# A change to a kernel

A Trainium2 kernel in Tile for eight cores. Each change is traced through the code before it is run; then its result is given, and at the end why.

## The inputs

From the reference program:

~~~python
D_MODEL = 1024
BATCH = 1
SEQ = 2048
DEPTH = 1
GLA_HEADS = 4
GLA_DK = 64
GLA_DV = 128
GLA_KEY_W = GLA_HEADS * GLA_DK
GLA_VAL_W = GLA_HEADS * GLA_DV
GLA_GATE_RANK = 16
GLA_GATE_NORMALIZER = 16.0
GLA_CHUNK = 64
POOL_GROUPS = 4
POOL_WINDOWS = (2, 4, 8, 16)
POOL_W = D_MODEL // 2
POOL_GW = POOL_W // POOL_GROUPS
IN_WIDTHS = (GLA_KEY_W, GLA_KEY_W, GLA_VAL_W, GLA_VAL_W, GLA_GATE_RANK, POOL_W, D_MODEL, D_MODEL)
D_IN = sum(IN_WIDTHS)
N_GROUPS = 4
EXPERTS_PER_GROUP = 8
N_EXPERTS = N_GROUPS * EXPERTS_PER_GROUP
TOP_K_IN_GROUP = 2
D_EXPERT = 256
MOE_BLOCK = 128
NORM_EPS = 1e-6
kernel_name = "hybrid_gla_pool_hmoe_block"
_drawn_inputs = setup_float32
def setup_float32(seed: int = 0) -> dict:
    key = jax.random.key(0)
    ks = jax.random.split(key, 24)
    L, D = DEPTH, D_MODEL
    nrm = lambda k, shape, s: jax.random.normal(k, shape, jnp.float32) * s
    return {
        "x": nrm(ks[0], (BATCH, SEQ, D), 1.0),
        "norm1_g": 1.0 + nrm(ks[1], (L, D), 0.05),
        "w_in": nrm(ks[2], (L, D, D_IN), D ** -0.5),
        "w_alpha_up": nrm(ks[3], (L, GLA_GATE_RANK, GLA_KEY_W), GLA_GATE_RANK ** -0.5),
        "b_alpha": nrm(ks[4], (L, GLA_KEY_W), 0.1),
        "gla_norm_g": 1.0 + nrm(ks[5], (L, GLA_VAL_W), 0.05),
        "w_gla_branch": nrm(ks[6], (L, GLA_VAL_W, D), GLA_VAL_W ** -0.5),
        "pool_w": nrm(ks[7], (L, POOL_GROUPS, POOL_GW, POOL_GW), POOL_GW ** -0.5),
        "pool_scale": 1.0 + nrm(ks[8], (L, POOL_W), 0.05),
        "w_pool_branch": nrm(ks[9], (L, POOL_W, D), POOL_W ** -0.5),
        "w_out": nrm(ks[10], (L, D, D), D ** -0.5),
        "norm2_g": 1.0 + nrm(ks[11], (L, D), 0.05),
        "w_router_group": nrm(ks[12], (L, D, N_GROUPS), D ** -0.5),
        "b_router_group": nrm(ks[13], (L, N_GROUPS), 0.01),
        "w_router_expert": nrm(ks[14], (L, N_GROUPS, D, EXPERTS_PER_GROUP), D ** -0.5),
        "b_router_expert": nrm(ks[15], (L, N_GROUPS, EXPERTS_PER_GROUP), 0.01),
        "w_exp_gate": nrm(ks[16], (L, N_EXPERTS, D, D_EXPERT), D ** -0.5),
        "w_exp_up": nrm(ks[17], (L, N_EXPERTS, D, D_EXPERT), D ** -0.5),
        "w_exp_down": nrm(ks[18], (L, N_EXPERTS, D_EXPERT, D), D_EXPERT ** -0.5),
        "norm_f_g": 1.0 + nrm(ks[19], (D,), 0.05),
    }
def setup_float32(seed=0):
    import zlib
    import numpy as np
    out = dict(_drawn_inputs(seed))
    spreads = {}
    factors = {'b_router_group': 6.509, 'b_router_expert': 4.598}
    for name, (base, spread) in spreads.items():
        noise = np.random.default_rng([zlib.crc32(name.encode()), seed]).standard_normal(out[name].shape)
        drawn = base * np.exp(spread * noise) if base else spread * noise
        out[name] = __import__('jax').numpy.asarray(drawn.astype(out[name].dtype))
    for name, factor in factors.items():
        out[name] = (out[name] * factor).astype(out[name].dtype)
    return out
def setup_inputs():
    return {k: jnp.asarray(v).astype(jnp.bfloat16) for k, v in setup_float32(0).items()}
~~~

## The kernel

This version passes the check below. Parts that the changes do not touch are left out, as marked.

~~~python
import numpy as np
import ml_dtypes
import concourse.bass as bass
from concourse import mybir
from concourse.libnrt import PhysicalAddress, get_dma_mask_from_physical, logical_to_physical_core_id
BF = mybir.dt.bfloat16
F32 = mybir.dt.float32
U32 = mybir.dt.uint32
ACT = mybir.ActivationFunctionType
ALU = mybir.AluOpType
AX = mybir.AxisListType
T = 256
HALO = 16
D = 1024
EPS = 1e-6
CAP = 32
HC, AT = 16, 10
SLOTS, TS = 2 * HC, 2 * AT
GROUPS = [list(range(8))]
AXES = ("core_a", "core_b", "hbm")
CQ, CK, CV, CR, CA, CU, CGG, CGP = 0, 256, 512, 1024, 1536, 1552, 2064, 3088
LNEXP, EXPTANH, SILU = "natural_log_exp_and_others", "exp_and_others", "silu_and_others"
def input_shard_spec():
    return {
        "x": (None, AXES, None),
    }
def _const_table():
    p = np.arange(128)
    ident = np.eye(128)
    causal = ((p[:, None] // 64) == (p[None, :] // 64)) & (p[:, None] <= p[None, :])
    tri = p[:, None] < p[None, :]
    ones = np.ones((128, 128))
    row = lambda a: np.broadcast_to(a.reshape(1, -1), (128, a.size))
    t = np.concatenate([ident, causal, tri, ones, ones / 128.0, row(np.arange(1, 33)), row(np.arange(32)),
                        row(np.arange(32) // 8), row(2 * np.arange(AT)[None] + np.arange(2)[:, None] + 1),
                        row(TS - 2 * np.arange(AT)[None] - np.arange(2)[:, None])], axis=1)
    return np.ascontiguousarray(t.astype(ml_dtypes.bfloat16))
C_ID, C_CAUSAL, C_TRI, C_ONES, C_MEAN, C_IOTA1, C_IOTA0, C_GIOTA, C_SLOT, C_END = 0, 128, 256, 384, 512, 640, 672, 704, 736, 736 + 2 * TS
def _core_table():
    rows = []
    for pid in range(8):
# ... lines 42 to 46 left out
        add = np.where(np.arange(8) < pid, 0.0, -1e30)
        sel = (np.arange(8) == pid - 1) * 1.0
        corr = np.ones((4, 16))
        if pid == 0:
            for g, w in enumerate((2, 4, 8, 16)):
# ... lines 52 to 55 left out
K_M, K_ADD, K_SEL, K_CORR, K_END = 0, 64, 72, 80, 144
V_G1, V_BAL, V_GNG, V_PSC, V_G2, V_END = 0, 8, 10, 14, 18, 26
V_SPLIT = 10
class _Pinned:
    def __init__(self, tc, eng):
        self._tc, self._eng = tc, eng
    def __getattr__(self, name):
        f = getattr(self._eng, name)
        return lambda *a, **k: self._tc.keep_in_program_order(f(*a, **k))
def kernel(tc, ins, outs):
    nc = tc.nc
    v, g, sy = nc.vector, nc.gpsimd, nc.sync
    s, pe, gp = _Pinned(tc, nc.scalar), _Pinned(tc, nc.tensor), _Pinned(tc, nc.gpsimd)
    vp = _Pinned(tc, v)
    out = outs[0]
# ... lines 71 to 73 left out
    with ExitStack() as st:
        P = st.enter_context(tc.sbuf_pool(name="persist", bufs=1))
        BIG = st.enter_context(tc.sbuf_pool(name="big", bufs=1))
        PS = st.enter_context(tc.tile_pool(name="ps", bufs=8, space=bass.MemoryType.PSUM))
        def ps(dtype=F32, n=512):
            return PS.tile([128, n], dtype, name="ps", tag="ps")
        w_in = BIG.tile([128, 8, 4112], BF, name="w_in", offset=0)
        OB = 65792
        wgla = BIG.tile([128, 4, 1024], BF, name="wgla", offset=OB)
        wpool = BIG.tile([128, 4, 1024], BF, name="wpool", offset=OB + 8192)
        wout = BIG.tile([128, 8, 1024], BF, name="wout", offset=OB + 16384)
        cbf = P.tile([128, C_END], BF, name="cbf")
        kst = P.tile([128, K_END], F32, name="kst")
        xt = P.tile([128, 2, D], BF, name="xt")
        gfb = P.tile([128, D], BF, name="gfb")
        g2b = P.tile([128, D], BF, name="g2b")
        vrow = P.tile([V_SPLIT, 128], BF, name="vrow")
        vrow2 = P.tile([V_END - V_SPLIT, 128], BF, name="vrow2")
        vec = P.tile([128, V_END], F32, name="vec")
        wal = P.tile([16, 256], BF, name="wal")
        plw = P.tile([128, 4, 128], BF, name="plw")
        wrb = P.tile([128, 8, 36], BF, name="wrb")
        brb = P.tile([128, 36], BF, name="brb")
        mT = P.tile([128, 8, T], BF, name="mT")
        PA_cm = tc.sbuf_pool(name="pa", bufs=1)
        PA = PA_cm.__enter__()
        hT = PA.tile([128, 8, T], BF, name="hT")
        sg = PA.tile([128, 8, T], BF, name="sg")
        sp = PA.tile([128, 8, T], BF, name="sp")
        srecv = PA.tile([128, 8, 322], F32, name="srecv")
        win = ins["w_in"][0].rearrange("(k p) c -> p k c", p=128)
        x3d = ins["x"][0].rearrange("(i p) d -> i p d", p=128)
        def vload(q, tile_, nm, o, n):
            q.dma_start(out=tile_[o:o + n, :], in_=ins[nm][0].rearrange("(k p) -> k p", p=128))
# ... lines 108 to 126 left out
        def late_loads(after):
            first = sy.dma_start(out=plw[:], in_=ins["pool_w"][0].rearrange("g c d -> c g d"))
            tc.add_manual_dep(first.ins, after.ins.name, mybir.DependencyInfo(mybir.DependencyClass.Sync, mybir.DependencyReason.DATA),
                              reason="exchange first")
            sy.dma_start(out=wpool[:], in_=ins["w_pool_branch"][0].rearrange("(k p) c -> p k c", p=128))
            sy.dma_start(out=wgla[:], in_=ins["w_gla_branch"][0].rearrange("(k p) c -> p k c", p=128))
            sy.dma_start(out=wout[:], in_=ins["w_out"][0].rearrange("(k p) c -> p k c", p=128))
            for gi in range(4):
                sy.dma_start(out=wrb[:, :, 8 * gi:8 * gi + 8],
                             in_=ins["w_router_expert"][0, gi].rearrange("(k p) e -> p k e", p=128))
            sy.dma_start(out=wrb[:, :, 32:36], in_=ins["w_router_group"][0].rearrange("(k p) e -> p k e", p=128))
            sy.dma_start(out=brb[:, 0:32],
                         in_=ins["b_router_expert"][0].rearrange("(o g) e -> o (g e)", o=1).broadcast_to([128, 32]))
            sy.dma_start(out=brb[:, 32:36], in_=ins["b_router_group"][0:1, :].broadcast_to([128, 4]))
            sy.dma_start(out=g2b[:], in_=ins["norm2_g"][0:1, :].broadcast_to([128, D]))
            sy.dma_start(out=gfb[:], in_=ins["norm_f_g"].rearrange("(o d) -> o d", o=1).broadcast_to([128, D]))
        ident = cbf[:, C_ID:C_ID + 128]
        causal = cbf[:, C_CAUSAL:C_CAUSAL + 128]
        tri = cbf[:, C_TRI:C_TRI + 128]
        ones = cbf[:, C_ONES:C_ONES + 128]
        mean = cbf[:, C_MEAN:C_MEAN + 128]
        iota1 = cbf[:, C_IOTA1:C_IOTA1 + 32]
# ... lines 149 to 152 left out
        epsb = P.tile([128, 1], F32, name="epsb")
        reset = PA.tile([128, T], F32, name="reset")
# ... lines 155 to 157 left out
        qpad = PA.tile([128, 2, 2, T], BF, name="qpad")
        kpad = PA.tile([128, 4, 256], BF, name="kpad")
        g.memset(qpad[64:128, :, 0, :], 0.0)
        g.memset(qpad[0:64, :, 1, :], 0.0)
        g.memset(kpad[:], 0.0)
        def rstd_from(dst, ss, n):
            s.activation(dst, ss, ACT.Ln, scale=1.0 / n, bias=epsb[:dst.shape[0]])
            s.activation(dst, dst, ACT.Exp, scale=-0.5)
        wsrc = P.tile([128, 128], BF, name="wsrc")
        v.memset(wsrc[:], 1.0)
        def keep_warm(n):
            pw = ps()
            for _ in range(n):
                pe.matmul(pw[:].rearrange("p (r f) -> p r f", r=4), lhsT=wsrc[:],
                          rhs=wsrc[:].unsqueeze(1).broadcast_to([128, 4, 128]), start=True, stop=True)
        keep_warm(9)
        s.preload_act_table_set(LNEXP)
        h0 = PA.tile([128, 2, D], BF, name="h0", tag="h0")
        junk = PA.tile([128, 2, D], BF, name="junk", tag="junk")
        ss1 = PA.tile([128, 2, 2], F32, name="ss1")
        rs1 = PA.tile([128, 2], F32, name="rs1")
# ... lines 179 to 184 left out
        pvec = ps(BF, 1024)
        pe.transpose(pvec[:, 0:V_SPLIT], vrow[:], ident[:V_SPLIT, :V_SPLIT])
        vp.tensor_tensor(rs1[:, 1:2], ss1[:, 1, 0:1], ss1[:, 1, 1:2], op=ALU.add)
        for i in range(2):
# ... lines 189 to 192 left out
        for i in range(2):
            keep_warm(2)
            for q in range(4):
                pt = ps(BF, 1024)
                for k in range(2):
                    pe.transpose(pt[:, k * 128:(k + 1) * 128], h0[:, i, (2 * q + k) * 128:(2 * q + k + 1) * 128], ident)
                cols = slice(i * 128, (i + 1) * 128)
                if (i, q) in ((0, 1), (0, 3), (1, 1)):
                    for k in range(2):
                        s.activation(hT[:, 2 * q + k, cols], pt[:, k * 128:(k + 1) * 128], ACT.Copy, scale=vc(V_G1 + 2 * q + k))
                else:
                    vp.tensor_tensor(hT[:, 2 * q:2 * q + 2, cols], pt[:, 0:256].rearrange("p (k t) -> p k t", k=2),
                                     vec[:, V_G1 + 2 * q:V_G1 + 2 * q + 2].unsqueeze(2).broadcast_to([128, 2, 128]), op=ALU.mult)
        def proj(dst, col, m=128):
            for k in range(8):
                pe.matmul(dst, lhsT=w_in[:, k, col:col + m], rhs=hT[:, k, :], start=k == 0, stop=k == 7)
        pal = ps()
        proj(pal[:16, 0:T], CA, m=16)
        alow = PA.tile([16, T], BF, name="alow")
# ... lines 212 to 215 left out
        for hp in range(2):
            pe.matmul(pz[:, hp * T:(hp + 1) * T], lhsT=wal[:, hp * 128:(hp + 1) * 128], rhs=alow[:], start=True, stop=True)
        proj(pk[:, T:2 * T], CK + 128)
        za = PA.tile([128, 2, T], F32, name="za", tag="f2k", bufs=5)
        zm = PA.tile([128, 2, T], F32, name="zm", tag="f2k", bufs=5)
        for hp in range(2):
# ... lines 222 to 226 left out
        bc = PA.tile([128, 2, T], F32, name="bc", tag="f2k", bufs=5)
        for hp in range(2):
            v.tensor_tensor_scan(bc[:, hp, :], reset[:], zm[:, hp, :], 0.0, op0=ALU.mult, op1=ALU.add)
        eb = PA.tile([128, 2, T], F32, name="eb", tag="f2k", bufs=5)
        enb = PA.tile([128, 2, T], F32, name="enb", tag="f2k", bufs=5)
        s.activation(enb[:], bc[:], ACT.Exp, scale=-1.0 / 16)
        s.activation(eb[:], bc[:], ACT.Exp, scale=1.0 / 16)
        dec = PA.tile([128, 2, 4], F32, name="dec")
        v.tensor_copy(dec[:], eb[:, :, 63::64])
        kdec = PA.tile([128, 2, T], BF, name="kdec")
        kend = PA.tile([128, 2, T], BF, name="kend")
        pq = ps()
        for hp in range(2):
            proj(pq[:, hp * T:(hp + 1) * T], CQ + hp * 128)
        v.tensor_tensor(kdec[:], pk[:].rearrange("p (h t) -> p h t", h=2), enb[:], op=ALU.mult)
        for hp in range(2):
            v.tensor_tensor(kend[:, hp, :].rearrange("p (n t) -> p n t", n=4),
                            kdec[:, hp, :].rearrange("p (n t) -> p n t", n=4),
                            dec[:, hp, :].unsqueeze(2).broadcast_to([128, 4, 64]), op=ALU.mult)
        pq3 = pq[:].rearrange("p (h t) -> p h t", h=2)
        vt = PA.tile([128, 2, 512], BF, name="vt")
        for i in range(2):
# ... lines 249 to 252 left out
        N = HALO + T
        uu = PA.tile([128, 4, N], F32, name="uu")
        for a in range(2):
            pu = ps()
            for b in range(2):
                proj(pu[:, b * T:(b + 1) * T], CU + (2 * a + b) * 128)
            s.copy(uu[:, 2 * a:2 * a + 2, HALO:], pu[:].rearrange("p (b t) -> p b t", b=2))
        pvec = ps(BF, 1024)
        nv = V_END - V_SPLIT
        pe.transpose(pvec[:, 0:nv], vrow2[:], ident[:nv, :nv])
        s.copy(vec[:, V_SPLIT:], pvec[:, 0:nv])
        for i in range(2):
            pt = ps(BF, 1024)
            for hp in range(2):
                pe.transpose(pt[:, hp * 128:(hp + 1) * 128], kend[:, hp, i * 128:(i + 1) * 128], ident)
            s.copy(kpad[0:64, 2 * i, :], pt[0:64, 0:256])
            v.tensor_copy(kpad[64:128, 2 * i + 1, :], pt[64:128, 0:256])
        inc = PA.tile([128, 4, 2, 128], F32, name="inc")
        for n in range(4):
            pi = ps()
            for hp in range(2):
                pe.matmul(pi[:, hp * 256:(hp + 1) * 256], lhsT=kpad[:, n, hp * 128:(hp + 1) * 128],
                          rhs=vt[:, n // 2, hp * 256:(hp + 1) * 256], start=True, stop=True)
            pi3 = pi[:].rearrange("p (h x) -> p h x", h=2)
            s.copy(inc[0:64, n], pi3[0:64, :, 0:128])
            v.tensor_copy(inc[64:128, n], pi3[64:128, :, 128:256])
        spay = PA.tile([128, 322], F32, name="spay")
        t2 = PA.tile([128, 2, 128], F32, name="t2")
        t3 = PA.tile([128, 2, 128], F32, name="t3")
        g.tensor_copy(spay[:, 258:322].rearrange("p (a t) -> p a t", a=4), uu[:, :, T:N])
        v.tensor_reduce(spay[:, 256:258], bc[:, :, 63::64], axis=AX.X, op=ALU.add)
        for hp in range(2):
            v.scalar_tensor_tensor(t2[:, hp], inc[:, 0, hp], dec[:, hp, 1:2], inc[:, 1, hp], op0=ALU.mult, op1=ALU.add)
            v.scalar_tensor_tensor(t3[:, hp], t2[:, hp], dec[:, hp, 2:3], inc[:, 2, hp], op0=ALU.mult, op1=ALU.add)
            last = v.scalar_tensor_tensor(spay[:, hp * 128:(hp + 1) * 128], t3[:, hp], dec[:, hp, 3:4], inc[:, 3, hp],
                                          op0=ALU.mult, op1=ALU.add)
        with tc.collective(replica_groups=GROUPS, shared_outs=[srecv[:]], sems=1) as cc:
            n_ = cc.remote_dma_broadcast_einops(srecv[:], spay[:], remote_sem=cc.sems[0], repeat="R p f -> S p R f")
            cc.wait_inc(cc.sems[0], n_, acquire=[srecv[:]])
        late_loads(last)
        for c in range(2):
            a, b = 64 * c, 64 * c + 64
            v.scalar_tensor_tensor(qpad[a:b, :, c, :], pq3[a:b], 0.125, eb[a:b], op0=ALU.mult, op1=ALU.mult)
        dcum = PA.tile([128, 2, 4], F32, name="dcum")
        v.tensor_tensor(dcum[:, :, 2:3], dec[:, :, 0:1], dec[:, :, 1:2], op=ALU.mult)
        v.tensor_tensor(dcum[:, :, 3:4], dcum[:, :, 2:3], dec[:, :, 2:3], op=ALU.mult)
        scT = PA.tile([128, 2, 2, 2, 128], BF, name="scT")
        for i in range(2):
            for hp in range(2):
                psx = ps()
                pe.matmul(psx[:, 0:256].rearrange("p (c t) -> p c t", c=2), lhsT=kdec[:, hp, i * 128:(i + 1) * 128],
                          rhs=qpad[:, hp, :, i * 128:(i + 1) * 128], start=True, stop=True)
                v.tensor_tensor(scT[:, i, hp], psx[:, 0:256].rearrange("p (c t) -> p c t", c=2),
                                causal.unsqueeze(1).broadcast_to([128, 2, 128]), op=ALU.mult)
        s.preload_act_table_set(EXPTANH)
        rr = PA.tile([128, 4, T], BF, name="rr")
        th = PA.tile([128, 4, T], F32, name="th", tag="th")
        for a in range(2):
            pr = ps()
            for b in range(2):
                proj(pr[:, b * T:(b + 1) * T], CR + (2 * a + b) * 128)
            pr3 = pr[:].rearrange("p (b t) -> p b t", b=2)
            s.activation(th[:, 2 * a:2 * a + 2], pr3, ACT.Tanh, scale=0.5)
            v.scalar_tensor_tensor(rr[:, 2 * a:2 * a + 2], th[:, 2 * a:2 * a + 2], 1.0, pr3, op0=ALU.add, op1=ALU.mult)
        def gate(col, dst, a):
            pg = ps()
            for b in range(2):
                proj(pg[:, b * T:(b + 1) * T], col + (2 * a + b) * 128)
            s.activation(dst[:, 2 * a:2 * a + 2], pg[:].rearrange("p (b t) -> p b t", b=2), ACT.Tanh, scale=0.5)
        gate(CGG, sg, 0)
        gate(CGG, sg, 1)
        hsel = PA.tile([128, 8, 64], F32, name="hsel", tag="f2k", bufs=5)
# ... lines 325 to 329 left out
        sA = PA.tile([128, 4, N], F32, name="sA")
        g.tensor_tensor(sA[:, :, 1:N], uu[:, :, 1:N], uu[:, :, 0:N - 1], op=ALU.add)
        lw3 = PA.tile([128, 2, 8, 8], F32, name="lw3")
        lw = PA.tile([128, 2, 8], F32, name="lw")
        for hp in range(2):
# ... lines 335 to 339 left out
        S0 = PA.tile([128, 2, 128], F32, name="S0")
        Sb = PA.tile([128, 4, 2, 128], BF, name="Sb")
        for c in range(7):
            for hp in range(2):
                f = slice(hp * 128, hp * 128 + 128)
                if c == 0:
                    vp.tensor_scalar(S0[:, hp], srecv[:, 0, f], lw[:, hp, 0:1], None, op0=ALU.mult)
                else:
                    vp.scalar_tensor_tensor(S0[:, hp], srecv[:, c, f], lw[:, hp, c:c + 1], S0[:, hp], op0=ALU.mult, op1=ALU.add)
        for hp in range(2):
# ... lines 350 to 357 left out
        sB = PA.tile([128, 3, N], F32, name="sB")
        dT = PA.tile([128, 4, T], BF, name="dT")
        def window(gi, src, w):
            g.tensor_tensor(src[:, HALO:2 * HALO], src[:, HALO:2 * HALO], kst[:, K_CORR + 16 * gi:K_CORR + 16 * gi + 16], op=ALU.mult)
            vp.scalar_tensor_tensor(dT[:, gi], src[:, HALO:N], 1.0 / w, uu[:, gi, HALO:N], op0=ALU.mult, op1=ALU.subtract)
# ... lines 363 to 365 left out
        oT = PA.tile([128, 4, T], BF, name="oT")
        o2 = PA.tile([128, 4, T], BF, name="o2", tag="junk")
        on = PA.tile([128, 4, T], F32, name="on", tag="th")
        ro = PA.tile([128, 4, T], F32, name="ro", tag="h0")
        pms = []
        for hp in range(2):
            po = ps()
            po3 = po[:].rearrange("p (c t) -> p c t", c=2)
            first = True
            for i in range(2):
                for c in range(2):
                    h = 2 * hp + c
                    pe.matmul(po3[:, c, i * 128:(i + 1) * 128], lhsT=vt[:, i, h * 128:(h + 1) * 128],
                              rhs=scT[:, i, hp, c, :], start=first, stop=False, skip_group_check=True)
                    first = False
            for n in range(4):
                pe.matmul(po3[:, :, n * 64:(n + 1) * 64], lhsT=Sb[:, n, hp], rhs=qpad[:, hp, :, n * 64:(n + 1) * 64],
                          start=False, stop=n == 3, skip_group_check=True)
            hs = slice(2 * hp, 2 * hp + 2)
            s.activation(o2[:, hs], po3, ACT.Square)
            for c in range(2):
# ... lines 387 to 391 left out
        mix = PA.tile([128, 4, T], BF, name="mix")
        gate(CGP, sp, 2)
        gate(CGP, sp, 3)
        for a in range(2):
            pm = ps()
            for b in range(2):
                gi = 2 * a + b
                pe.matmul(pm[:, b * T:(b + 1) * T], lhsT=plw[:, gi, :], rhs=dT[:, gi, :], start=True, stop=True)
            v.tensor_tensor(mix[:, 2 * a:2 * a + 2], pm[:].rearrange("p (b t) -> p b t", b=2),
                            vec[:, V_PSC + 2 * a:V_PSC + 2 * a + 2].unsqueeze(2).broadcast_to([128, 2, T]), op=ALU.mult)
        for hp in range(2):
            pm_ = ps()
            pe.matmul(pm_[:], lhsT=mean, rhs=o2[:, 2 * hp:2 * hp + 2].rearrange("p c t -> p (c t)"), start=True, stop=True)
            pms.append(pm_)
        s.preload_act_table_set(LNEXP)
        for hp in range(2):
            hs = slice(2 * hp, 2 * hp + 2)
            s.activation(ro[:, hs], pms[hp][:].rearrange("p (c t) -> p c t", c=2), ACT.Ln, bias=epsb[:])
            s.activation(ro[:, hs], ro[:, hs], ACT.Exp, scale=-0.5)
            v.scalar_tensor_tensor(oT[:, hs], on[:, hs], 0.5, ro[:, hs], op0=ALU.mult, op1=ALU.mult)
        m1 = PA.tile([128, 8, T], F32, name="m1")
        for a in range(4):
            pyp = ps()
            for b in range(2):
                d0 = (2 * a + b) * 128
                for k in range(4):
                    pe.matmul(pyp[:, b * T:(b + 1) * T], lhsT=wpool[:, k, d0:d0 + 128], rhs=mix[:, k, :], start=k == 0, stop=k == 3)
            ds = slice(2 * a, 2 * a + 2)
            v.scalar_tensor_tensor(m1[:, ds], sp[:, ds], 1.0, pyp[:].rearrange("p (b t) -> p b t", b=2), op0=ALU.add, op1=ALU.mult)
        for a in range(4):
            pyg = ps()
            for b in range(2):
                d0 = (2 * a + b) * 128
                for k in range(4):
                    pe.matmul(pyg[:, b * T:(b + 1) * T], lhsT=wgla[:, k, d0:d0 + 128], rhs=oT[:, k, :], start=k == 0, stop=k == 3)
            ds = slice(2 * a, 2 * a + 2)
            m2 = PA.tile([128, 2, T], F32, name="m2", tag="f2k", bufs=5)
            v.scalar_tensor_tensor(m2[:], sg[:, ds], 1.0, pyg[:].rearrange("p (b t) -> p b t", b=2), op0=ALU.add, op1=ALU.mult)
# ... lines 430 to 432 left out
        PC = st.enter_context(tc.sbuf_pool(name="pc", bufs=1, reuse_waits="tile"))
        def expert_load(dst, nm, e):
            return sy.dma_start(out=dst, in_=ins[nm][0][bass.ds(e, 1)].rearrange("o (k p) f -> p (o k) f", p=128))
        wg, wu, wd = [], [], []
        for j in range(4):
            o = j * 12288
            wg.append(BIG.tile([128, 8, 256], BF, name=f"wg{j}", offset=o))
            wu.append(BIG.tile([128, 8, 256], BF, name=f"wu{j}", offset=o + 4096))
            wd.append(BIG.tile([128, 2, 1024], BF, name=f"wd{j}", offset=o + 8192))
            for nm, dst in (("w_exp_gate", wg[j][:]), ("w_exp_up", wu[j][:]), ("w_exp_down", wd[j][:])):
                expert_load(dst, nm, pid * 4 + j)
        yr = BIG.tile([128, 4, 2, D], BF, name="yr", offset=49152)
        recv = BIG.tile([128, 4, 8, 256], BF, name="recv", offset=OB)
        yb = BIG.tile([128, 4, 2, D], BF, name="yb", offset=OB + 16384)
        R = lambda name, shape, dt=F32: PC.tile([128] + shape, dt, name=name)
        x2 = R("x2", [2, D])
        h2b = PC.tile([128, 2, D], BF, name="h2b", tag="h2b")
        xg = PC.tile([128, 2, D], BF, name="xg", tag="s23")
        x2T = PC.tile([128, 2, 2, 8, 128], BF, name="x2T", tag="x2T")
        xhl = PC.tile([128, 2, 2, D], BF, name="xhl", tag="xhl")
        jk2 = R("jk2", [D], BF)
        rs2 = R("rs2", [2])
        L = R("L", [2, 40])
# ... lines 456 to 461 left out
        NP = 4
# ... lines 463 to 465 left out
        def outproj(i, q):
            o, n = pieces[i][q]
            px = ps()
            for k in range(8):
                pe.matmul(px[:, 0:n], lhsT=mT[:, k, i * 128:(i + 1) * 128], rhs=wout[:, k, o:o + n], start=k == 0, stop=k == 7)
            f = slice(o, o + n)
            vp.scalar_tensor_tensor(xhl[:, i, 0, f], px[:, 0:n], 0.5, xt[:, i, f], op0=ALU.mult, op1=ALU.add)
            vp.scalar_tensor_tensor(x2[:, i, f], px[:, 0:n], 0.5, xt[:, i, f], op0=ALU.mult, op1=ALU.add)
            (vp if (i, q) in ((1, 1), (1, 2)) else g).tensor_tensor(xhl[:, i, 1, f], x2[:, i, f], xhl[:, i, 0, f], op=ALU.subtract)
            g.tensor_tensor(xg[:, i, f], x2[:, i, f], g2b[:, f], op=ALU.mult)
        def square2(i, q):
            f = slice(pieces[i][q][0], sum(pieces[i][q]))
            s.activation(jk2[:, f], x2[:, i, f], ACT.Square, accum_out=ss2[:, i, q:q + 1])
        def trans(i, q, hl):
            o, n = pieces[i][q]
            k0, kn = o // 128, n // 128
            pt = ps(BF, 1024)
            for kk in range(kn):
                pe.transpose(pt[:, kk * 128:(kk + 1) * 128], xhl[:, i, hl, (k0 + kk) * 128:(k0 + kk + 1) * 128], ident)
            (vp.tensor_copy if hl else s.copy)(x2T[:, i, hl, k0:k0 + kn], pt[:, 0:n].rearrange("p (k t) -> p k t", k=kn))
        def raw_logits(i, q, hl):
            if i not in plog:
                plog[i] = ps()
            o, n = pieces[i][q]
            for k in range(o // 128, (o + n) // 128):
                for wq in ((0,) if hl else (0, 1)):
                    pe.matmul(plog[i][:, 0:36], lhsT=x2T[:, i, hl, k], rhs=wrh[:, wq, k], start=(k, hl, wq) == (0, 0, 0),
                              stop=(k, hl) == (7, 1), skip_group_check=True)
        part = R("part", [2, NP])
        def partial2(i, q):
            if q == 0:
                vp.tensor_scalar(part[:, i, 0:1], ss2[:, i, 0:1], 1.0 / D, EPS, op0=ALU.mult, op1=ALU.add)
            else:
                vp.scalar_tensor_tensor(part[:, i, q:q + 1], ss2[:, i, q:q + 1], 1.0 / D, part[:, i, q - 1:q], op0=ALU.mult, op1=ALU.add)
        def rstd2(i):
            n = len(pieces[i])
            s.activation(rs2[:, i:i + 1], ss2[:, i, n - 1:n], ACT.Ln, scale=1.0 / D, bias=part[:, i, n - 2:n - 1])
            s.activation(rs2[:, i:i + 1], rs2[:, i:i + 1], ACT.Exp, scale=-0.5)
        def norm2(i):
            s.activation(h2b[:, i], xg[:, i], ACT.Copy, scale=rs2[:, i:i + 1])
        mx, mi = R("mx", [2, 2, 8]), R("mi", [2, 2, 8], U32)
        pen, em = R("pen", [2, 32]), R("em", [2, 32])
        M12, M, W = R("M12", [2, 2, 32], BF), R("M", [2, 32], BF), R("W", [2, 32])
# ... lines 509 to 511 left out
        Q = R("Q", [2, 32], BF)
        def choose(i):
            yield vp.scalar_tensor_tensor(L[:, i, 0:36], plog[i][:, 0:36], rs2[:, i:i + 1], br[:], op0=ALU.mult, op1=ALU.add)
            yield vp.max(mx[:, i, 0], L[:, i, 32:40])
            yield vp.max_index(mi[:, i, 0], mx[:, i, 0], L[:, i, 32:40])
            yield vp.tensor_tensor(pen[:, i], giu[:], mi[:, i, 0, 0:1].broadcast_to([128, 32]), op=ALU.not_equal)
            yield vp.scalar_tensor_tensor(em[:, i], pen[:, i], -1e30, L[:, i, 0:32], op0=ALU.mult, op1=ALU.add)
            yield vp.max(mx[:, i, 1], em[:, i])
            yield vp.max_index(mi[:, i, 1], mx[:, i, 1], em[:, i])
            yield vp.tensor_tensor(M12[:, i], iou[:].unsqueeze(1).broadcast_to([128, 2, 32]),
                                   mi[:, i, 1, 0:2].unsqueeze(2).broadcast_to([128, 2, 32]), op=ALU.is_equal)
            yield vp.tensor_tensor(M[:, i], M12[:, i, 0], M12[:, i, 1], op=ALU.add)
        def run(*seqs):
            for seq in seqs:
                for _ in seq:
                    pass
        pos = ps()
        pp, pn, pn1 = [pos[:, 0:32], pos[:, 32:64]], pos[:, 64:96], pos[:, 96:128]
        n0, cap1, ex0, kept = R("n0", [32]), R("cap1", [32]), R("ex0", [32]), R("kept", [32])
        capM, posS = R("capM", [32]), R("posS", [128])
        def position(i):
            for b in range(2):
                pe.matmul(pp[i], lhsT=tri, rhs=M12[:, i, b], start=b == 0, stop=b == 1)
        ng, gd, gsum = R("ng", [2]), R("gd", [2, 4]), R("gsum", [2])
        dv, wt, den = R("dv", [2]), R("wt", [2, 2]), R("den", [2])
        def gate_weights(i):
            c = slice(i, i + 1)
            vp.tensor_scalar(ng[:, c], mx[:, i, 0, 0:1], -1.0, None, op0=ALU.mult)
            s.activation(gd[:, i], L[:, i, 32:36], ACT.Exp, bias=ng[:, c], accum_out=gsum[:, c])
            vp.tensor_tensor(dv[:, c], mx[:, i, 1, 1:2], mx[:, i, 1, 0:1], op=ALU.subtract)
            s.activation(dv[:, c], dv[:, c], ACT.Exp)
        def gate_weights2(i):
            c = slice(i, i + 1)
            yield vp.scalar_tensor_tensor(den[:, c], dv[:, c], 1.0, gsum[:, c], op0=ALU.add, op1=ALU.mult)
            yield vp.reciprocal(wt[:, i, 0:1], den[:, c])
            yield vp.tensor_tensor(wt[:, i, 1:2], wt[:, i, 0:1], dv[:, c], op=ALU.mult)
            yield vp.tensor_scalar(W[:, i], M12[:, i, 0], wt[:, i, 0:1], None, op0=ALU.mult)
            yield vp.scalar_tensor_tensor(W[:, i], M12[:, i, 1], wt[:, i, 1:2], W[:, i], op0=ALU.mult, op1=ALU.add)
        oh = R("oh", [2, 4, 8 * TS], BF)
        ohw = R("ohw", [2, 4, 256], BF)
        wct = R("wct", [4, 2, 2, 128], BF)
        g.memset(ohw[:], 0.0)
        alo = (0, HC - AT)
        def weigh(i, j):
            gp.tensor_tensor(ohw[:, i, j].rearrange("p (h c a) -> p h c a", h=2, c=8)[:, :, :, alo[i]:alo[i] + AT],
                             oh[:, i, j].rearrange("p (c h a) -> p h c a", c=8, h=2),
                             W[:, i, j::4].unsqueeze(1).unsqueeze(3).broadcast_to([128, 2, 8, AT]), op=ALU.mult)
        def one_hot(i, j):
            vp.tensor_tensor(oh[:, i, j].rearrange("p (c x) -> p c x", c=8),
                             Q[:, i, j::4].unsqueeze(2).broadcast_to([128, 8, TS]),
                             slot_of[:, i].rearrange("p h a -> p (h a)").unsqueeze(1).broadcast_to([128, 8, TS]), op=ALU.is_equal)
        s01 = PC.tile([128, 2, 8, 8, 32], BF, name="s01", tag="s01")
        s23 = PC.tile([128, 2, 8, 8, 32], BF, name="s23b", tag="s23")
        send = [s01[:, 0], s01[:, 1], s23[:, 0], s23[:, 1]]
        pds = {}
        def place(j, i):
            for q in range(4):
                if (j, q) not in pds:
                    pds[j, q] = ps()
                for kk in range(2):
                    k = 2 * q + kk
                    dst = pds[j, q][:, kk * 256:(kk + 1) * 256].rearrange("p (x a) -> p x a", a=HC)[:, :, alo[i]:alo[i] + AT]
                    pe.matmul(dst, lhsT=h2b[:, i, k * 128:(k + 1) * 128], rhs=oh[:, i, j].rearrange("p (x a) -> p x a", a=AT),
                              start=(kk, i) == (0, 0), stop=(kk, i) == (1, 1), skip_group_check=True)
        def ship(j, q, eng):
            src = pds[j, q][:].rearrange("p (k c x) -> p c k x", k=2, c=8)
            (s.copy if eng is s else vp.tensor_copy)(send[j][:, :, 2 * q:2 * q + 2, :], src)
        c0, c1 = choose(0), choose(1)
        outproj(0, 0)
# ... lines 581 to 615 left out
        norm2(0)
        for _ in range(4):
            next(c0)
        next(c1)
        next(c0)
        next(c1)
        next(c0)
        next(c1)
        next(c0)
        next(c1)
        run(c0)
        next(c1)
        gate_weights(0)
        norm2(1)
        position(0)
        pe.matmul(pn, lhsT=ones, rhs=M[:, 0], start=True, stop=True)
        keep_warm(3)
        def slots0():
            yield vp.scalar_tensor_tensor(Q[:, 0], pp[0], 1.0, M[:, 0], op0=ALU.add, op1=ALU.mult)
            yield one_hot(0, 0)
            yield vp.tensor_scalar(n0[:], pn, float(TS), -float(SLOTS), op0=ALU.min, op1=ALU.add)
            yield vp.tensor_scalar(cap1[:], n0[:], -1.0, float(TS), op0=ALU.mult, op1=ALU.min)
        from itertools import zip_longest
        for _ in zip_longest(c1, slots0()):
            pass
        vp.tensor_tensor(capM[:], cap1[:], M[:, 1], op=ALU.mult)
        position(1)
        place(0, 0)
        pe.matmul(pn1, lhsT=ones, rhs=M[:, 1], start=True, stop=True)
        keep_warm(2)
        vp.scalar_tensor_tensor(kept[:], pp[1], 0.0, capM[:], op0=ALU.add, op1=ALU.is_lt)
        vp.scalar_tensor_tensor(Q[:, 1], pp[1], 1.0, kept[:], op0=ALU.add, op1=ALU.mult)
        one_hot(1, 0)
        one_hot(0, 1)
        one_hot(1, 1)
        cc_cm = tc.collective(replica_groups=GROUPS, shared_outs=[recv[:], yr[:]], sems=8)
        cc = cc_cm.__enter__()
        qov, ncnt, un = R("qov", [2, 32]), R("ncnt", [32]), R("un", [32])
        for j in range(4):
            if j:
                place(j, 0)
            place(j, 1)
            for q in range(4):
                ship(j, q, s if q in ((0, 2, 3) if j % 2 else (0, 2)) else v)
                if (j, q) == (0, 3):
                    vp.tensor_copy(posS[:], pos[:, 0:128])
            if j == 0:
# ... lines 663 to 698 left out
        ogu = PC.tile([128, 2, 8, 256], BF, name="ogu", tag="x2T")
        og, ou, od = ogu[:, 0], ogu[:, 1], R("od", [2, 1024], BF)[:]
        e_top = nc.values_load(cmi[0:1, 0:1], engines=[mybir.EngineType.SP], min_val=0, max_val=31)
        def prefetch(after):
            for nm, dst in (("w_exp_gate", og), ("w_exp_up", ou), ("w_exp_down", od)):
                q = expert_load(dst, nm, e_top)
                tc.add_manual_dep(q.ins, after.ins.name, mybir.DependencyInfo(mybir.DependencyClass.Sync, mybir.DependencyReason.DATA),
                                  reason="exchange first")
        def swiglu(dst, wg_, wu_, rhs, n, pg, pu):
            for pp_, w_ in ((pg, wg_), (pu, wu_)):
                for f in range(2):
                    for k in range(8):
                        nc.tensor.matmul(pp_[:, f * n:(f + 1) * n], lhsT=w_[:, k, f * 128:(f + 1) * 128], rhs=rhs[:, k, :],
                                         start=k == 0, stop=k == 7)
            nc.scalar.activation(osl[:, 0:2 * n], pg[:, 0:2 * n], ACT.Silu)
            v.tensor_tensor(dst, osl[:, 0:2 * n], pu[:, 0:2 * n], op=ALU.mult)
        osl = R("osl", [512])
        wcto = PC.tile([CAP, 2, 128], BF, name="wcto")
        ox, oac1, oy = R("ox", [8, CAP], BF), R("oac1", [2, CAP], BF), PC.tile([CAP, D], BF, name="oy")
        g.memset(oy[:, 0:1], 0.0)
        def overflow_rows():
            pt, b1 = ps(BF, 1024), ps()
            for i in range(2):
                pe.transpose(pt[0:CAP, i * 128:(i + 1) * 128], ohwo[:, i], ident)
            for k in range(8):
                for i in range(2):
                    pe.matmul(b1[:, k * CAP:(k + 1) * CAP], lhsT=h2b[:, i, k * 128:(k + 1) * 128], rhs=oho[:, i],
                              start=i == 0, stop=i == 1)
            v.tensor_copy(wcto[:].rearrange("a i t -> a (i t)"), pt[0:CAP, 0:256])
            v.tensor_copy(ox[:].rearrange("p k a -> p (k a)"), b1[:, 0:8 * CAP])
        def overflow(pcs, over, more):
            with tc.If(over > 0):
                pt, b1, b2, b3 = ps(BF, 1024), ps(), ps(), ps()
                swiglu(oac1[:].rearrange("p f x -> p (f x)"), og, ou, ox, CAP, b2, b3)
                for c in range(2):
                    py = b2 if c else b1
                    for f in range(2):
                        nc.tensor.matmul(py[0:CAP, :], lhsT=oac1[:, f, :], rhs=od[:, f, c * 512:(c + 1) * 512], start=f == 0, stop=f == 1)
                    (nc.scalar.copy if c else v.tensor_copy)(oy[:, c * 512:(c + 1) * 512], py[0:CAP, :])
                for i in range(2):
                    for c in range(2):
                        nc.tensor.matmul(pcs[i, c][:], lhsT=wcto[:, i, :], rhs=oy[:, c * 512:(c + 1) * 512], start=False, stop=False,
                                         skip_group_check=True)
                with tc.If(more > 0):
                    cap2, Wov, left = R("cap2", [32]), R("Wov", [2, 32]), R("left", [32], I32)
                    hTo, oac, ow = R("hTo", [8, T], BF), R("oac", [2, T], BF), R("ow", [2])
                    yw = R("yw", [512], BF)
                    v.tensor_scalar(cap2[:], eqm[:], float(CAP), 0.5, op0=ALU.mult, op1=ALU.add)
                    v.tensor_tensor(left[:], ncnt[:], cap2[:], op=ALU.is_gt)
                    for i in range(2):
                        v.tensor_tensor(Wov[:, i], qov[:, i], cap2[:], op=ALU.is_gt)
                        v.tensor_tensor(Wov[:, i], Wov[:, i], W[:, i], op=ALU.mult)
                        for k in range(8):
                            nc.tensor.transpose(pt[:, k * 128:(k + 1) * 128], h2b[:, i, k * 128:(k + 1) * 128], ident)
                        v.tensor_copy(hTo[:, :, i * 128:(i + 1) * 128], pt[:].rearrange("p (k t) -> p k t", k=8))
                    with tc.For_i(0, 32) as e:
                        n_e = nc.values_load(left[0:1, bass.ds(e, 1)], min_val=0, max_val=1)
                        with tc.If(n_e > 0):
                            for nm, dst in (("w_exp_gate", og), ("w_exp_up", ou), ("w_exp_down", od)):
                                expert_load(dst, nm, e)
                            v.tensor_copy(ow[:].unsqueeze(2), Wov[:, :, bass.ds(e, 1)])
                            swiglu(oac[:].rearrange("p f x -> p (f x)"), og, ou, hTo, T, b2, b3)
                            for i in range(2):
                                for c in range(2):
                                    py = (b1, b2)[c]
                                    for f in range(2):
                                        nc.tensor.matmul(py[:], lhsT=oac[:, f, i * 128:(i + 1) * 128], rhs=od[:, f, c * 512:(c + 1) * 512],
                                                         start=f == 0, stop=f == 1)
                                    v.tensor_scalar(yw[:], py[:], ow[:, i:i + 1], None, op0=ALU.mult)
                                    nc.tensor.matmul(pcs[i, c][:], lhsT=ident, rhs=yw[:], start=False, stop=False, skip_group_check=True)
        def weights_T(j):
            pt = ps(BF, 1024)
            for h in range(2):
                for i in range(2):
                    pe.transpose(pt[:, (2 * h + i) * 128:(2 * h + i + 1) * 128], ohw[:, i, j, h * 128:(h + 1) * 128], ident)
            v.tensor_copy(wct[:, j], pt[:, 0:512].rearrange("p (h i t) -> p h i t", h=2, i=2))
        acs = {}
        def gate_up(j):
            pg, pu = ps(), ps()
            rj = recv[:, j].rearrange("p r (k h a) -> p k h r a", k=8, h=2)
            for (pp_, w_) in ((pg, wg[j]), (pu, wu[j])):
                for f in range(2):
                    for k in range(8):
                        pe.matmul(pp_[:, f * 256:(f + 1) * 256].rearrange("p (h r a) -> p h r a", h=2, r=8),
                                  lhsT=w_[:, k, f * 128:(f + 1) * 128], rhs=rj[:, k], start=k == 0, stop=k == 7)
            sl = PC.tile([128, 512], F32, name="sl", bufs=2)
            ac = PC.tile([128, 2, 256], BF, name="ac", bufs=2)
            s.activation(sl[:], pg[:], ACT.Silu)
            last_ = v.tensor_tensor(ac[:].rearrange("p f x -> p (f x)"), sl[:], pu[:], op=ALU.mult)
            acs[j] = ac
            return last_
        def down(j):
            ac = acs[j]
            for h in range(2):
                for c in range(2):
                    py = ps()
                    for f in range(2):
                        pe.matmul(py[:], lhsT=ac[:, f, h * 128:(h + 1) * 128], rhs=wd[j][:, f, c * 512:(c + 1) * 512],
                                  start=f == 0, stop=f == 1)
                    (s.copy if c else v.tensor_copy)(yb[:, j, h, c * 512:(c + 1) * 512], py[:])
            n_ = cc.remote_dma_broadcast_einops(yr[:, j].rearrange("p h d -> p (h d)"), yb[:, j].rearrange("p h d -> p (h d)"),
                                                remote_sem=cc.sems[4 + j], rearrange="R (S a) f -> S (R a) f")
            cc.wait_inc(cc.sems[4 + j], n_, acquire=[yr[:, j]])
        pcs = {}
        def combine(i, c, js):
            if (i, c) not in pcs:
                pcs[i, c] = ps()
                for hl in range(2):
                    pe.matmul(pcs[i, c][:], lhsT=ident, rhs=xhl[:, i, hl, c * 512:(c + 1) * 512], start=hl == 0, stop=False,
                              skip_group_check=True)
            for j in js:
                for h in range(2):
                    pe.matmul(pcs[i, c][:], lhsT=wct[:, j, h, i], rhs=yr[:, j, h, c * 512:(c + 1) * 512],
                              start=False, stop=(j, h) == (3, 1), skip_group_check=True)
        for c in range(2):
            combine(0, c, ())
        weights_T(0)
        weights_T(1)
        gate_up(0)
        weights_T(2)
        weights_T(3)
        prefetch(gate_up(1))
        over = nc.values_load(flags[0:1, 0:1], min_val=0, max_val=2 * T)
        more = nc.values_load(flags[0:1, 1:2], min_val=0, max_val=2 * T)
        overflow_rows()
        down(0)
        gate_up(2)
        down(1)
        gate_up(3)
        down(2)
        down(3)
        cc_cm.__exit__(None, None, None)
        stage = BIG.tile([128, 8, 2, D], BF, name="stage", offset=0)
        x3 = PC.tile([128, 2, D], F32, name="x3", tag="s01")
        ss3, rs3 = R("ss3", [2, 2]), R("rs3", [2])
        fo = PC.tile([128, 2, D], BF, name="fo", tag="h2b")
        for c in range(2):
            combine(0, c, (0, 1, 2))
        for c in range(2):
            combine(1, c, ())
        overflow(pcs, over, more)
        nc.scalar.copy(jk2[0:1, 0:1], oy[0:1, 0:1])
        s.preload_act_table_set(LNEXP)
        with tc.collective(replica_groups=GROUPS, shared_outs=[stage[:]], sems=4) as c3:
            for i in range(2):
                for c in range(2):
                    combine(i, c, (0, 1, 2, 3) if i else (3,))
                    f = slice(c * 512, (c + 1) * 512)
                    s.activation(jk2[:, f], pcs[i, c][:], ACT.Square, accum_out=ss3[:, i, c:c + 1])
                    if c == 0:
                        vp.tensor_scalar(ss3[:, i, 0:1], ss3[:, i, 0:1], 1.0 / D, EPS, op0=ALU.mult, op1=ALU.add)
                    vp.tensor_tensor(x3[:, i, f], pcs[i, c][:], gfb[:, f], op=ALU.mult)
                s.activation(rs3[:, i:i + 1], ss3[:, i, 1:2], ACT.Ln, scale=1.0 / D, bias=ss3[:, i, 0:1])
                s.activation(rs3[:, i:i + 1], rs3[:, i:i + 1], ACT.Exp, scale=-0.5)
# ... lines 853 to 855 left out
            for arm in tc.SwitchCoreId([mybir.EngineType.Pool, mybir.EngineType.SP], n=128):
# ... lines 857 to 866 left out
                for step in ((0, None), (0, 0), (1, None), (0, 1), (1, 0), (1, 1)):
                    i, far = step
                    if far is None:
                        sy.dma_start(out=rows[i][:, 0], in_=fo[:, i])
                        continue
                    rs = range(4, 8) if far else range(1, 4)
                    total = sum(bin(mask_of(logical_to_physical_core_id(base + q, arm.node_id_4))).count("1") for q in rs)
                    part = stage[:, rs[0]:rs[-1] + 1, i]
# ... lines 875 to 877 left out
~~~

## The check

Each version is built for the chip and then run in the instruction-level simulator with its race detector on. The run must end, and the outputs must be finite and agree with the reference within bounds. A version can fail by a data race, a semaphore race, a deadlock, NaN or inf, wrong values, a read of memory that it has not written, or a refusal by the build. The simulator fills memory that was never written with NaN and refuses most reads of bytes that still belong to an earlier tile. Tile gives a tile its slot at its first write; tiles of one tag take their slots in the order in which the code first writes them, while other ready work may be reordered; a deadlock over slots is found when the kernel is built. The race detector takes semaphore waits and drains, with what follows from them, as order. Queue order serves between TensorE's matmuls and transposes, except in the row-tile case below; on another engine it does not order a compute instruction's write after an earlier compute instruction's read, whatever the distance. It also counts as data races, when nothing orders them, two engines on one PSUM bank and 32-partition quadrant, reads included; two matmuls from different row tiles of one tiling mode into one bank and quadrant; and two Pool instructions in which different Q7 cores both read or both write the same 16 partitions, the cores being counted from each operand's start partition. A wait on an engine's compute instruction covers its earlier compute instructions. Most reads of SBUF or PSUM bytes last written under another tensor's name are refused, padding included.

## Change 1, to the kernel above

~~~diff
--- before.py
+++ after.py
@@ -267,6 +267,15 @@
                 pe.transpose(pt[:, hp * 128:(hp + 1) * 128], kend[:, hp, i * 128:(i + 1) * 128], ident)
             s.copy(kpad[0:64, 2 * i, :], pt[0:64, 0:256])
             v.tensor_copy(kpad[64:128, 2 * i + 1, :], pt[64:128, 0:256])
+        for c in range(2):
+            a, b = 64 * c, 64 * c + 64
+            v.scalar_tensor_tensor(qpad[a:b, :, c, :], pq3[a:b], 0.125, eb[a:b], op0=ALU.mult, op1=ALU.mult)
+        psx = {}
+        for i in range(2):
+            for hp in range(2):
+                psx[i, hp] = ps()
+                pe.matmul(psx[i, hp][:, 0:256].rearrange("p (c t) -> p c t", c=2), lhsT=kdec[:, hp, i * 128:(i + 1) * 128],
+                          rhs=qpad[:, hp, :, i * 128:(i + 1) * 128], start=True, stop=True)
         inc = PA.tile([128, 4, 2, 128], F32, name="inc")
         for n in range(4):
             pi = ps()
@@ -290,19 +299,13 @@
             n_ = cc.remote_dma_broadcast_einops(srecv[:], spay[:], remote_sem=cc.sems[0], repeat="R p f -> S p R f")
             cc.wait_inc(cc.sems[0], n_, acquire=[srecv[:]])
         late_loads(last)
-        for c in range(2):
-            a, b = 64 * c, 64 * c + 64
-            v.scalar_tensor_tensor(qpad[a:b, :, c, :], pq3[a:b], 0.125, eb[a:b], op0=ALU.mult, op1=ALU.mult)
         dcum = PA.tile([128, 2, 4], F32, name="dcum")
         v.tensor_tensor(dcum[:, :, 2:3], dec[:, :, 0:1], dec[:, :, 1:2], op=ALU.mult)
         v.tensor_tensor(dcum[:, :, 3:4], dcum[:, :, 2:3], dec[:, :, 2:3], op=ALU.mult)
         scT = PA.tile([128, 2, 2, 2, 128], BF, name="scT")
         for i in range(2):
             for hp in range(2):
-                psx = ps()
-                pe.matmul(psx[:, 0:256].rearrange("p (c t) -> p c t", c=2), lhsT=kdec[:, hp, i * 128:(i + 1) * 128],
-                          rhs=qpad[:, hp, :, i * 128:(i + 1) * 128], start=True, stop=True)
-                v.tensor_tensor(scT[:, i, hp], psx[:, 0:256].rearrange("p (c t) -> p c t", c=2),
+                v.tensor_tensor(scT[:, i, hp], psx[i, hp][:, 0:256].rearrange("p (c t) -> p c t", c=2),
                                 causal.unsqueeze(1).broadcast_to([128, 2, 128]), op=ALU.mult)
         s.preload_act_table_set(EXPTANH)
         rr = PA.tile([128, 4, T], BF, name="rr")
@@ -627,9 +630,21 @@
         next(c1)
         gate_weights(0)
         norm2(1)
+        pcs = {}
+        def combine(i, c, js):
+            if (i, c) not in pcs:
+                pcs[i, c] = ps()
+                for hl in range(2):
+                    pe.matmul(pcs[i, c][:], lhsT=ident, rhs=xhl[:, i, hl, c * 512:(c + 1) * 512], start=hl == 0, stop=False,
+                              skip_group_check=True)
+            for j in js:
+                for h in range(2):
+                    pe.matmul(pcs[i, c][:], lhsT=wct[:, j, h, i], rhs=yr[:, j, h, c * 512:(c + 1) * 512],
+                              start=False, stop=(j, h) == (3, 1), skip_group_check=True)
         position(0)
         pe.matmul(pn, lhsT=ones, rhs=M[:, 0], start=True, stop=True)
-        keep_warm(3)
+        for c in range(2):
+            combine(0, c, ())
         def slots0():
             yield vp.scalar_tensor_tensor(Q[:, 0], pp[0], 1.0, M[:, 0], op0=ALU.add, op1=ALU.mult)
             yield one_hot(0, 0)
@@ -641,10 +656,10 @@
         vp.tensor_tensor(capM[:], cap1[:], M[:, 1], op=ALU.mult)
         position(1)
         place(0, 0)
-        pe.matmul(pn1, lhsT=ones, rhs=M[:, 1], start=True, stop=True)
         keep_warm(2)
         vp.scalar_tensor_tensor(kept[:], pp[1], 0.0, capM[:], op0=ALU.add, op1=ALU.is_lt)
         vp.scalar_tensor_tensor(Q[:, 1], pp[1], 1.0, kept[:], op0=ALU.add, op1=ALU.mult)
+        pe.matmul(pn1, lhsT=ones, rhs=M[:, 1], start=True, stop=True)
         one_hot(1, 0)
         one_hot(0, 1)
         one_hot(1, 1)
@@ -735,10 +750,12 @@
                     for f in range(2):
                         nc.tensor.matmul(py[0:CAP, :], lhsT=oac1[:, f, :], rhs=od[:, f, c * 512:(c + 1) * 512], start=f == 0, stop=f == 1)
                     (nc.scalar.copy if c else v.tensor_copy)(oy[:, c * 512:(c + 1) * 512], py[0:CAP, :])
-                for i in range(2):
-                    for c in range(2):
-                        nc.tensor.matmul(pcs[i, c][:], lhsT=wcto[:, i, :], rhs=oy[:, c * 512:(c + 1) * 512], start=False, stop=False,
-                                         skip_group_check=True)
+                for c in range(2):
+                    b4 = b3 if c else b1
+                    f = slice(c * 512, (c + 1) * 512)
+                    nc.tensor.matmul(b4[:], lhsT=wcto[:, 1, :], rhs=oy[:, f], start=True, stop=True)
+                    v.tensor_tensor(xhl[:, 1, 1, f], b4[:], xhl[:, 1, 1, f], op=ALU.add)
+                    nc.tensor.matmul(pcs[0, c][:], lhsT=wcto[:, 0, :], rhs=oy[:, f], start=False, stop=False, skip_group_check=True)
                 with tc.If(more > 0):
                     cap2, Wov, left = R("cap2", [32]), R("Wov", [2, 32]), R("left", [32], I32)
                     hTo, oac, ow = R("hTo", [8, T], BF), R("oac", [2, T], BF), R("ow", [2])
@@ -765,7 +782,11 @@
                                         nc.tensor.matmul(py[:], lhsT=oac[:, f, i * 128:(i + 1) * 128], rhs=od[:, f, c * 512:(c + 1) * 512],
                                                          start=f == 0, stop=f == 1)
                                     v.tensor_scalar(yw[:], py[:], ow[:, i:i + 1], None, op0=ALU.mult)
-                                    nc.tensor.matmul(pcs[i, c][:], lhsT=ident, rhs=yw[:], start=False, stop=False, skip_group_check=True)
+                                    if i:
+                                        lo = xhl[:, 1, 1, c * 512:(c + 1) * 512]
+                                        v.tensor_tensor(lo, yw[:], lo, op=ALU.add)
+                                    else:
+                                        nc.tensor.matmul(pcs[0, c][:], lhsT=ident, rhs=yw[:], start=False, stop=False, skip_group_check=True)
         def weights_T(j):
             pt = ps(BF, 1024)
             for h in range(2):
@@ -799,19 +820,6 @@
             n_ = cc.remote_dma_broadcast_einops(yr[:, j].rearrange("p h d -> p (h d)"), yb[:, j].rearrange("p h d -> p (h d)"),
                                                 remote_sem=cc.sems[4 + j], rearrange="R (S a) f -> S (R a) f")
             cc.wait_inc(cc.sems[4 + j], n_, acquire=[yr[:, j]])
-        pcs = {}
-        def combine(i, c, js):
-            if (i, c) not in pcs:
-                pcs[i, c] = ps()
-                for hl in range(2):
-                    pe.matmul(pcs[i, c][:], lhsT=ident, rhs=xhl[:, i, hl, c * 512:(c + 1) * 512], start=hl == 0, stop=False,
-                              skip_group_check=True)
-            for j in js:
-                for h in range(2):
-                    pe.matmul(pcs[i, c][:], lhsT=wct[:, j, h, i], rhs=yr[:, j, h, c * 512:(c + 1) * 512],
-                              start=False, stop=(j, h) == (3, 1), skip_group_check=True)
-        for c in range(2):
-            combine(0, c, ())
         weights_T(0)
         weights_T(1)
         gate_up(0)
@@ -834,8 +842,6 @@
         fo = PC.tile([128, 2, D], BF, name="fo", tag="h2b")
         for c in range(2):
             combine(0, c, (0, 1, 2))
-        for c in range(2):
-            combine(1, c, ())
         overflow(pcs, over, more)
         nc.scalar.copy(jk2[0:1, 0:1], oy[0:1, 0:1])
         s.preload_act_table_set(LNEXP)
~~~

### Trace

1. The hunks in order.
 - Hunk 1: the two `qpad` writes (DVE) and the four score matmuls move ahead of the `inc` loop. `psx` becomes a dict, so four tiles of tag "ps" are held at once.
 - Hunk 2: the old place keeps only the `scT` multiplies, reading `psx[i, hp]`.
 - Hunk 3: `pcs` and `combine` are defined after `norm2(1)`. `keep_warm(3)` is replaced by `combine(0, c, ())` for c = 0, 1, which opens two banks early.
 - Hunk 4: the `pn1` matmul moves behind the reads `kept` and `Q[:, 1]`, in bank `pos`.
 - Hunks 5 and 6: inside the overflow `If`, rows i=1 are added to `xhl[:, 1, 1]` by DVE; rows i=0 still go to `pcs[0, c]`. Banks `b1` and `b3` are reused.
 - Hunk 7: the old `combine` definition and calls go.
 - Hunk 8: `combine(1, c, ())` before `overflow` goes.

2. Producers for hunk 1. `qpad[a:b, :, c, :]` is computed from `pq3[a:b]` and `eb[a:b]`. Both `proj(pq...)` calls and `s.activation(eb[:]...)` stand earlier, and `kdec` is written just after them. The other halves of `qpad` come from the two `g.memset` calls. For c=1 the partitions are 64:128 on output, PSUM input and SBUF input alike. Only one input is in PSUM and only one tensor is in SBUF, so the Trainium skill's two hazards for VectorE (two PSUM inputs; two SBUF inputs in different quadrants) are absent. Legal.

3. Slots in hunk 1. The pool has `bufs=8`. The four `psx` tiles stay live until the `scT` multiplies. Then `pi` for n=0..3 takes slots; each is released by the two copies to `inc`. Worst case: 4 `psx` + 4 `pi` = 8, and `pq` has been released by the `qpad` writes. Could the `scT` multiplies wait for something that needs a ninth bank? Each reads `psx[i, hp]` and `causal`, neither from a later PE instruction. The next "ps" tile, `pr` for a=0, can take a slot of an evacuated `pi` or `psx`. No cycle.

4. Banks in hunk 1. `psx[i, hp]` is its own tile with `start=True, stop=True`, columns 0:256, read over 0:256. Nothing else touches the bank meanwhile. The read on DVE follows the matmul by a dependence that Tile tracks. `late_loads(last)` still names the last `spay` write, which is unmoved.

5. Names for hunk 3. `combine` closes over `ident`, `xhl`, `wct`, `yr` and `pcs`. `wct = R("wct", ...)` and `yr` are created above. With `js=()` only `ident` and `xhl[:, 0, hl]` are read. Are all columns of `xhl[:, 0]` written by then? Lines 581-615 are left out in the printed text, but `choose(0)` has already run on `plog[0]`, whose group stops only at `(k, hl) == (7, 1)`, and `trans` feeds it from `xhl`. The old site read the same bytes, and nothing printed between the two sites writes `xhl`.

6. Slots in hunk 3, first trip. At `combine(0, 0, ())` the live tiles are `pos` and possibly `plog[0]`, `plog[1]`. Their reads, the first `next` of `c0` and of `c1`, stand earlier. After it: `pos` 1 + `pcs` 2 = 3. `place(0, 0)` opens `pds[0, 0..3]`: 7. `keep_warm(2)` takes the eighth, which no one reads, so it releases after its matmuls. `place(0, 1)` adds none, because its keys exist.

7. Later trips. For j=1, `place(1, 0)` needs four tiles. The `pw` slot is free, `pos` frees after `posS`, and `pds[0, q]` frees as each `ship(0, q, ...)` finishes; those copies need only `place(0, *)`. For j=3 the count is `pcs` 2 + 4 + what is still shipping from j=2, and the shipping waits on no later PE work. Lines 663-698 are left out, so their "ps" use cannot be counted; the printed lines leave two banks beyond `pcs` and one j's `pds`. From `weights_T(0)` on, `pcs[0, *]` was live in the old order too.

8. Long-open groups. `pcs[0, c]` receives `start=True` at hl=0 and every later matmul has `start=False`. The Trainium skill's PSUM page says that `first_mm` clears written-bits over the whole bank on the quadrants written. The bank belongs to this tile alone until the end, so no other `start` can clear its bits. Closed.

9. Hunk 4. Bank `pos` holds `pp[0]`, `pp[1]`, `pn`, `pn1` in columns 0:128. Does `pn1` with `start=True` spoil `pp[1]`? It clears bits, not data, and the `pp[1]` group has stopped at b=1. New is the order PE write after DVE read in one bank: `kept` and `Q[:, 1]` read `pp[1]`, then PE writes. Tile serializes same-bank pairs of two engines, so `pn1` waits for `Q[:, 1]`. Is there a cycle? `Q[:, 1]` needs `position(1)`, `capM` and `M[:, 1]`, all before `pn1`. `one_hot(1, 0)` needs only `Q[:, 1]`. `pn1`'s only printed reader is `posS`, emitted at `(j, q) == (0, 3)`, later. Order holds.

10. Hunk 5, matmul operands. `wcto[:, 1, :]` is [32, 128] and `oy[:, f]` is [32, 512], giving [128, 512] fp32, one bank. `wcto` is fully written in `overflow_rows()`, and both halves of `oy` by the copies above. For c=0, `b4 = b1`: its last reader is the DVE copy into `oy[:, 0:512]`, on which the new matmul depends through `oy` as well. For c=1, `b4 = b3`: its last reader is the swiglu multiply, upstream of `oac1` and so of `oy`. `start=True` clears older bits. These K=32 matmuls follow an intervening DVE read, so no concurrent write from another row tile meets them.

11. Hunk 5, the add. `v.tensor_tensor(xhl[:, 1, 1, f], b4[:], xhl[:, 1, 1, f])` has one PSUM and one SBUF input, output in place with identical access pattern. Does rounding hurt? `xhl[:, 1, 1]` is the bf16 low part, and after the add it holds roughly the expert contribution rounded to bf16, an error near 2^-9 of that contribution. `oy` is bf16 already, so the loss is of the same class.

12. Hunk 6. For i=1, `lo` gains `yw`, both bf16 in SBUF at partition 0; at most a few further roundings of the same size. For i=0 the identity matmul remains. `lo` is per c, so each half gets its own columns.

13. Is i=1 counted exactly once? `combine(1, c, (0, 1, 2, 3))` now opens `pcs[1, c]` after `overflow`, by matmuls over `xhl[:, 1, 0]` and `xhl[:, 1, 1]`. The `If` is a discrete scheduling unit, and Tile tracks the DVE write of `xhl` against this PE read. When `over` is 0, `xhl` is the unaltered residual. An earlier read of `xhl[:, 1, 1]` would have lost the addition; hunk 8 removed precisely that.

14. Slots at the end. In `overflow`: `pcs[0, *]` 2 + `pt, b1, b2, b3` 4 = 6, where the old order needed 8. `pcs[1, *]` comes afterwards. No SBUF tile is added anywhere.

15. Weighing: no fault is found. The riskiest access is the in-`If` update of `xhl[:, 1, 1]`, closed by the opening of `pcs[1, c]` only at `combine(i, c, (0, 1, 2, 3) if i else (3,))`. The tightest count is eight banks at `keep_warm(2)`, which fits. The residual doubt is the unseen use of banks in lines 663-698. The forecast is a pass.

Verdict before the run: it passes the check (chance of passing: 86 in 100).

### Result

The version passed the check.

## Why change 1 passed

A near version read memory that it had not written, or went out of bounds:

~~~text
concourse.bass_interp.WorkerFailure: Worker process crashed during simulation: 1 (exit code 1), 2 (exit code 1), 3 (exit code 1), 4 (exit code 1), 5 (exit code 1), 6 (exit code 1), 7 (exit code 1), 8 (exit code 1)
Worker 1 raised RuntimeError: Attempt to read data for sbuf tensor qpad_156 (id: 29) accessed memory that's partially uninitialized
(The other workers' errors are in this exception's `raised`, and on stderr.)
~~~

From that version to this one:

~~~diff
--- before.py
+++ after.py
@@ -268,4 +268,7 @@
             s.copy(kpad[0:64, 2 * i, :], pt[0:64, 0:256])
             v.tensor_copy(kpad[64:128, 2 * i + 1, :], pt[64:128, 0:256])
+        for c in range(2):
+            a, b = 64 * c, 64 * c + 64
+            v.scalar_tensor_tensor(qpad[a:b, :, c, :], pq3[a:b], 0.125, eb[a:b], op0=ALU.mult, op1=ALU.mult)
         psx = {}
         for i in range(2):
@@ -297,7 +300,4 @@
             cc.wait_inc(cc.sems[0], n_, acquire=[srecv[:]])
         late_loads(last)
-        for c in range(2):
-            a, b = 64 * c, 64 * c + 64
-            v.scalar_tensor_tensor(qpad[a:b, :, c, :], pq3[a:b], 0.125, eb[a:b], op0=ALU.mult, op1=ALU.mult)
         dcum = PA.tile([128, 2, 4], F32, name="dcum")
         v.tensor_tensor(dcum[:, :, 2:3], dec[:, :, 0:1], dec[:, :, 1:2], op=ALU.mult)
~~~

The easiest place to break was the moved score matmuls, which read `rhs=qpad[:, hp, :, i * 128:(i + 1) * 128]`, all 128 partitions and both c planes. The two memsets fill only `qpad[64:128, :, 0, :]` and `qpad[0:64, :, 1, :]`. The other two halves come only from `v.scalar_tensor_tensor(qpad[a:b, :, c, :], pq3[a:b], 0.125, eb[a:b], ...)`. The change moves that loop together with the matmuls and puts it directly before `psx = {}`. Its sources `pq` and `eb` are written before it.

The near version moved the matmuls but left the loop after `late_loads(last)`. Tile takes data dependence from the order in which the code writes accesses, so a later write cannot feed an earlier read. It would only have to wait for that read. The simulator then reports `qpad_156` as "partially uninitialized", which fits half of it being zeroed and half never written. The message names the tensor but not the instruction. The reader is likely the first score matmul, the earliest printed read of `qpad`.

The rule that decides the case, a refused read of unwritten memory, comes from the message and the stated check; the order comes from the code. On the chip the result is not run.

The trace in hindsight. The forecast was right. Step 2 decided it: it names the two computed halves of `qpad`, their sources, and the memsets for the rest, though it never writes out that the loop precedes the matmuls.

Step 9 is false in "New is the order PE write after DVE read in one bank". `position(1)` already wrote bank `pos` after DVE had read `pp[0]` and `pn` in `slots0`; only the reads of `pp[1]` before `pn1` are new.

The bank counts recount correctly: 4 + 4 = 8, then 1 + 2 + 4 + 1 = 8, and 2 + 4 = 6 in `overflow`. Steps 5 and 7 rested partly on left-out lines; the pass settles the open slot doubt of step 7 for the build. Whether the run entered the overflow arm is not shown.

To carry over. When matmuls are moved earlier, check that every write of their operand, counted by partition half and plane, moves ahead of them too; a memset of the padding halves does not cover the data halves.
